# A change to a kernel

A Trainium2 kernel in raw Bass. Each change is traced through the code before it is run; then its result is given, and at the end why.

## The inputs

From the reference program:

~~~python
D_MODEL = 1024
BATCH = 1
SEQ = 1024
DEPTH = 1
PLE_DIM = 256
MLA_HEADS = 4
QK_NOPE_DIM = 128
QK_ROPE_DIM = 64
QK_HEAD_DIM = QK_NOPE_DIM + QK_ROPE_DIM
V_HEAD_DIM = 128
Q_LORA_RANK = 256
KV_LORA_RANK = 128
ROPE_THETA = 10000.0
MLA_WIDTH = MLA_HEADS * V_HEAD_DIM
Q_BLOCK = 128
MLSTM_HEADS = 4
MLSTM_HEAD_DIM = 128
MLSTM_WIDTH = MLSTM_HEADS * MLSTM_HEAD_DIM
CONV_WIDTH = 4
CHUNK = 64
D_MIX = MLA_WIDTH + MLSTM_WIDTH
IN_SIZES = (Q_LORA_RANK, KV_LORA_RANK, QK_ROPE_DIM, MLSTM_WIDTH, MLSTM_WIDTH, MLSTM_WIDTH, MLSTM_WIDTH, MLSTM_HEADS, MLSTM_HEADS)
D_IN = sum(IN_SIZES)
D_FF = ((8 * D_MODEL + 3 * 256 - 1) // (3 * 256)) * 256
EPS = 1e-6
N_MIXERS = 2
POOL_EXPAND = 2
D_POOL = POOL_EXPAND * D_MODEL
POOL_WINDOWS = (2, 4, 8, 16)
N_POOL_GROUPS = len(POOL_WINDOWS)
POOL_GROUP = D_POOL // N_POOL_GROUPS
HEAD_DIM = 64
N_HEADS = D_MODEL // HEAD_DIM
N_KV = 4
HPG = N_HEADS // N_KV
D_ATT = N_HEADS * HEAD_DIM
D_KV = N_KV * HEAD_DIM
N_BRANCH = 3
def setup_inputs(seed=0):
    out = dict(first_inputs(seed))
    for name, value in second_inputs(seed + 1).items():
        if name != "x":
            out[name + "_2"] = value
    return out
def setup_inputs(seed=0):
    import zlib
    import numpy as np
    out = dict(_drawn_inputs(seed))
    spreads = {}
    factors = {'q_norm': 5.979,
     'kv_norm': 3.629,
     'conv_b': 18.407,
     'gate_bias_i': 200.0,
     'ln_g_2': 21.896,
     'ln_b_2': 22.506,
     'pool_scale_2': 73.297,
     'mlstm_norm': 7.061}
    for name, (base, spread) in spreads.items():
        noise = np.random.default_rng([zlib.crc32(name.encode()), seed]).standard_normal(out[name].shape)
        drawn = base * np.exp(spread * noise) if base else spread * noise
        out[name] = __import__('jax').numpy.asarray(drawn.astype(out[name].dtype))
    for name, factor in factors.items():
        out[name] = (out[name] * factor).astype(out[name].dtype)
    return out
~~~

## The kernel

This version passes the check below. Parts that the changes do not touch are left out, as marked.

~~~python
from contextlib import ExitStack
import concourse.bass as bass
from concourse import mybir
F32 = mybir.dt.float32
F32R = mybir.dt.float32r
I32 = mybir.dt.int32
ACT = mybir.ActivationFunctionType
ALU = mybir.AluOpType
AX = mybir.AxisListType
P = 128
S = 1024
D = 1024
HALF = 512
TB = S // P
# ... lines 15 to 19 left out
PLE = 256
HEADS = 4
NOPE, ROPE, VH = 128, 64, 128
# ... lines 23 to 28 left out
FG = DFF // 256
DP = 2048
GROUPS = 4
GW = DP // GROUPS
WINDOWS = (2, 4, 8, 16)
# ... lines 34 to 40 stand in the diff
TWO_PI_B = 0.0019350051879882812
TWO_PI_C = 2.0 * 3.141592653589793 - TWO_PI_A - TWO_PI_B
SMALL = {"allow_slow_non_contiguous": True}
ROUND = 12582912.0
class Chain:
    def __init__(self, sem):
        self.sem, self.at = sem, 0
    def mark(self, instruction):
        instruction.then_inc(self.sem, 1)
        self.at = self.at + 1
    def wait(self, engine):
        engine.wait_ge(self.sem, self.at)
    def do(self, engine, instruction):
        self.mark(instruction)
        self.wait(engine)
def build(nc, a, out):
    ctx = ExitStack()
    with ctx:
        def sem(name):
            return ctx.enter_context(nc.semaphore(name))
        N_DOWN = 7 * (FG // 2) + 2
# ... lines 62 to 67 left out
        A, B, C, E, M = 56 * KB, 120 * KB, 152 * KB, 184 * KB, 200 * KB
        SLOT = [0, 16 * KB, 32 * KB, C, C + 16 * KB]
        S2 = SLOT[2]
        w_hi = [at(f"w_hi{s}", [P, 2048], SLOT[s], F32R) for s in range(5)]
        w_lo = [at(f"w_lo{s}", [P, 2048], SLOT[s] + 8 * KB, F32R) for s in range(5)]
        stage = at("stage", [P, 2, 1024], 48 * KB)
        ident = at("ident", [P, P], M)
# ... lines 75 to 82 left out
        def col(n):
            c = used[0]
            used[0] += n
            assert used[0] <= 304
            return cols[:, c:c + n]
        q_gain, kv_gain = col(2), col(1)
        conv_at = used[0]
        conv_w, conv_b = col(32).rearrange("p (c j) -> p c j", j=CONV), col(8)
        inv_freq, sin_sign = col(1), col(1)
        gate_bias = col(2)
        pool_gain = col(16)
        inv_count = col(HALO)
        stat_a, stat_b, stat_c = col(8), col(8), col(8)
        stat_d, stat_e, stat_f = col(8), col(8), col(8)
        token = col(1)
        u_col, m_prev = col(8), col(8)
        floor_col = cols[:, conv_at:conv_at + HEADS * TB]
        head_gain = cols[:, conv_at + HEADS * TB:conv_at + HEADS * TB + HEADS]
# ... lines 101 to 106 stand in the diff
        junk0 = at("junk0", [P, D], B + 16 * KB)
        u_hi = at("u_hi", [P, KD, S], A, F32R)
# ... lines 109 to 199 left out
        d_hid = [(at(f"d_hid_hi{i}", [P, 2, HALF], A + 8 * KB * i, F32R),
                  at(f"d_hid_lo{i}", [P, 2, HALF], A + 8 * KB * i + 4 * KB, F32R)) for i in range(4)]
        d_w = [(at(f"d_w_hi{i}", [P, 2, HALF], o, F32R), at(f"d_w_lo{i}", [P, 2, HALF], o + 4 * KB, F32R))
# ... lines 203 to 206 left out
        p_nat = at("p_nat", [P, TB, PLE], C)
        p_hi = at("p_hi", [P, 2, S], S2, F32R)
# ... lines 209 to 249 left out
        ps = ctx.enter_context(nc.psum_tensor("ps", [P, 8, HALF], F32))
        psf = ps[:].rearrange("p b n -> p (b n)")
# ... lines 252 to 265 left out
        staged = [sem("staged0"), sem("staged1")]
        parted = [sem("parted0"), sem("parted1")]
# ... lines 268 to 274 left out
        conv_done, latent_ready = map(sem, ("conv_done", "latent_ready"))
        head_w, head_g, heads_in = sem("head_w"), sem("head_g"), sem("heads_in")
# ... lines 277 to 282 stand in the diff
        st_full, mk_full, e_ready, dt_ready, ib_ready, st_ready, mk_nat, kw_ready, qin_ready = map(sem, (
            "st_full", "mk_full", "e_ready", "dt_ready", "ib_ready", "st_ready", "mk_nat", "kw_ready", "qin_ready"))
        num_full, num_taken, cn_full, cn_done = map(sem, (
            "num_full", "num_taken", "cn_full", "cn_done"))
# ... lines 287 to 290 left out
            "msplit_ready", "mix_full", "mix_taken", "mix_used"))
# ... lines 292 to 297 stand in the diff
            "h_summed", "hid_first_stored", "d_hi", "d_lo_pool", "d_lo_dve", "wd_summed"))
# ... lines 299 to 304 left out
        p_in, pt2_full, p_hi_ready, p_split, pp_full, pp_taken = map(sem, (
            "p_in", "ple_t_full", "p_hi_ready", "p_split", "pp_full", "pp_taken"))
# ... lines 307 to 312 left out
        w_hi_ready = sem("w_hi_ready")
# ... lines 314 to 321 left out
        dve_own = Chain(sem("dve_own"))
        act_own = Chain(sem("act_own"))
        T_OUT, T_PLE, T_PG, T_POOL = 10, 14, 15, 19
# ... lines 325 to 336 left out
        def value_cols(s, k):
            hi, lo = (w[s][:].rearrange("p (h k n) -> p h k n", h=2, k=4) for w in (w_hi, w_lo))
# ... lines 339 to 368 left out
        ADDS = 4 * (N_DOWN + 2)
        def pair_stored(c):
            return 32 + 96 * c
        def d_split_by_dve(s):
            return s % 7 in (P6, P5, P3) if s < N_DOWN - 2 else s == N_DOWN - 1
        def d_split_at(s):
            return sum(d_split_by_dve(e) == d_split_by_dve(s) for e in range(s + 1))
        def d_banks(s):
# ... lines 377 to 382 stand in the diff
            return (wd_raw[0], wd_sum[1], wd_raw[2], wd_sum[0], wd_raw[1], wd_raw[3], wd_sum[1])[s % 7]
# ... lines 384 to 387 left out
        OUT_W = DOWN_W + N_DOWN + 7 * POOL_QUADS
        HI_W = N_DOWN + 7 * POOL_QUADS
# ... lines 390 to 412 left out
        def block_hi(q, o):
            return N_DOWN + 7 * q + (FIRST_ORDER.index(o) if q == 0 else o) + 1
# ... lines 415 to 426 left out
        PAIR_A, PAIR_B = slice(0, 64), slice(64, P)
# ... lines 428 to 436 stand in the diff
        TURN_LOW = (6, 8, 14, 16)
# ... lines 438 to 452 left out
        def sp_program(sp):
            def load(t, sources):
                for h in range(2):
                    sp.wait_ge(parted[h], t)
                    src, view = sources(h)
                    sp.dma_start(view, src).then_inc(staged[h], 16)
# ... lines 459 to 469 left out
            for h in range(2):
                sp.dma_start(view[h], src[h]).then_inc(staged[h], 16)
# ... lines 472 to 479 left out
            for h in range(2):
                sp.wait_ge(parted[h], 1)
                view = stage[:, h, :].rearrange("p (k n) -> p k n", k=4)
                rows = k_rows(w_in)[:, 4 * h:4 * h + 4, :]
                sp.dma_start(view[:, :, 0:192], rows[:, :, 256:448]).then_inc(staged[h], 16)
                sp.dma_start(view[:, :, 192:196], rows[:, :, 2496:2500]).then_inc(staged[h], 16)
                sp.dma_start(view[:, :, 224:228], rows[:, :, 2500:2504]).then_inc(staged[h], 16)
# ... lines 487 to 490 left out
            def value_tile(r):
                c0 = 512 * 3 - 64
# ... lines 493 to 501 left out
            def head_weights(h):
                wq, wkv = a["w_uq"][0].rearrange("(k p) n -> p k n", p=P), a["w_ukv"][0]
                half, c0 = ROPE // 2, h * (NOPE + ROPE)
                sp.dma_start(wqn_h[:], wq[:, :, c0:c0 + NOPE]).then_inc(head_w, 16)
# ... lines 506 to 540 left out
            sp.wait_ge(qp_ready, TURN_LOW[HEADS - 1])
            sp.dma_start(post_gain[:], a["attn_post_norm"][0].partition_broadcast(P)).then_inc(gains_in, 16)
            sp.wait_ge(s_full, 8 * HEADS)
# ... lines 544 to 579 left out
            for h in range(2):
                sp.wait_ge(parted[h], T_PLE)
# ... lines 582 to 627 left out
            for s in range(N_DOWN - 6):
# ... lines 629 to 641 left out
                if s == 1:
                    sp.wait_ge(prod_full, 7 * N_QUADS)
                    sp.wait_ge(quad_summed, 4 * N_QUADS)
                    sp.dma_start(p_nat[:], a["p"][0, 0].rearrange("(t p) c -> p t c", p=P)).then_inc(p_in, 16)
# ... lines 646 to 654 left out
            sp.wait_ge(w_split, DOWN_W + N_DOWN - 2)
# ... lines 656 to 673 left out
            for h in range(2):
                sp.wait_ge(parted[h], T_POOL)
# ... lines 676 to 758 left out
        def half(n):
            return slice(n * HALF, (n + 1) * HALF)
        def pool_program(pool):
# ... lines 762 to 780 left out
            own.mark(g.memset(m_prev[:, 0:1], 0.0))
            for t in range(HALO):
                own.mark(g.memset(inv_count[:, t:t + 1], 1.0 / (t + 1)))
            own.mark(g.memset(neg_inv_d, -1.0 / D))
            assert own.at == N_CONSTS
            def part_half(t, slot, staged_at, h):
                pool.wait_ge(staged[h], staged_at)
                if not isinstance(staged_at, int):
                    g.tensor_tensor(token, ones[:, 0:1], ones[:, 0:1], ALU.mult)
                hi, lo = w_hi[slot][:, 1024 * h:1024 * h + 1024], w_lo[slot][:, 1024 * h:1024 * h + 1024]
                pool_hi.do(pool, g.tensor_scalar(hi, stage[:, h, :], 1.0, 0.0, ALU.mult, ALU.add))
                g.tensor_tensor(lo, stage[:, h, :], hi.bitcast(F32), ALU.subtract).then_inc(parted[h], 1)
# ... lines 793 to 800 stand in the diff
            pool_hi.do(pool, g.tensor_scalar(w_hi[0][:, 1024:2048], stage[:, 1, :], 1.0, 0.0, ALU.mult, ALU.add))
            g.tensor_tensor(w_lo[0][:, 0:1024], stage[:, 0, :], w_hi[0][:, 0:1024].bitcast(F32),
                            ALU.subtract).then_inc(parted[0], 1)
            part(1, 1, 64)
            start = pool_hi.at
            with pool.Fori(1, 4, 1) as i:
                pool_hi.at = start + 4 * (i - 1)
                for e in range(2):
                    pool.wait_ge(in_full, 8 * i + 4 * e - 4)
                    part(2 * i + e, e, landed(2 * i + e))
            pool_hi.at = start + 12
            for t in (8, 9):
                pool.wait_ge(in_full, 4 * t)
                part(t, t % 2, landed(t))
# ... lines 815 to 820 left out
            def carried_queries(h, i):
# ... lines 822 to 824 left out
                g.tensor_tensor(q_in[:, i % 2, :], m_queries(h)[:, i * P:(i + 1) * P], inter[:, i % 2, :],
                                ALU.mult).then_inc(qin_ready, 1)
# ... lines 827 to 880 left out
            def split_block(slot, src):
                hi, lo = ring[slot]
                view = (lambda x: x[:].rearrange("p (k n) -> p k n", k=4)) if len(src.shape) == 3 else (lambda x: x[:])
                pool_hi.do(pool, g.tensor_scalar(view(hi), src, 1.0, 0.0, ALU.mult, ALU.add))
                g.tensor_tensor(view(lo), src, view(hi).bitcast(F32), ALU.subtract).then_inc(w_split, 1)
# ... lines 886 to 912 left out
            for i in range(2, FG):
# ... lines 914 to 920 stand in the diff
                    src, (hi, lo) = d_raw[s % 6], d_hid[s % 4]
                    pool.wait_ge(d_hi, s + 1)
# ... lines 923 to 933 stand in the diff
            part(T_PG + 2, 0, landed(T_PG + 2))
            pool.wait_ge(pg_full, 8)
            part(T_PG + 3, 1, landed(T_PG + 3))
            def pool_block_lo(q, o):
                src = pool_block(q, o)
                hi, lo = ring[o]
                pool.wait_ge(w_hi_ready, block_hi(q, o))
                g.tensor_tensor(as_blocks(lo, src), src, as_blocks(hi, src).bitcast(F32), ALU.subtract).then_inc(w_split, 1)
# ... lines 942 to 949 left out
            def out_weight_lo(i, o):
                src, (hi, lo) = w_out_block(o), d_w[(7 * i + o) % 4]
                pool.wait_ge(w_hi_ready, HI_W + 7 * i + o + 1)
                g.tensor_tensor(lo[:], src[:], hi[:].bitcast(F32), ALU.subtract).then_inc(w_split, 1)
            def out_rows_lo(i, o):
                src, (hi, lo) = g_block(o), o_g[(7 * i + o) % 4]
                pool.wait_ge(d_hi, N_DOWN + 7 * i + o + 1)
                g.tensor_tensor(lo[:], src, hi[:].bitcast(F32), ALU.subtract).then_inc(d_lo_pool, 1)
# ... lines 958 to 987 left out
        def pe_program(pe):
            mm, tr = nc.tensor.matmul, nc.tensor.transpose
            def tile_ready(t):
                pe.wait_ge(parted[0], t + 1)
                pe.wait_ge(parted[1], t + 1)
# ... lines 993 to 1081 left out
            def all_values():
                pe.wait_ge(heads_split, 1)
                for t in range(TB):
                    if t < 4:
                        pe.wait_ge(in_taken, 40 + t + 1)
                    else:
                        pe.wait_ge(qp_ready, TURN_READ[0, t // 2 - 2])
# ... lines 1089 to 1093 left out
            def up_queries(h):
# ... lines 1095 to 1097 left out
                for n in range(2):
                    if h == 0:
                        pe.wait_ge(up_taken, TAKEN_V[n])
                    latent_rows(ps[:, n, :], wqn_hi, wqn_lo, slice(0, NOPE), n).then_inc(up_full, 1)
            def up_rotary(pair, n, parts=(0, 1)):
# ... lines 1103 to 1110 left out
                for e in parts:
                    latent_rows(ps[:, turned_bank(pair, n, e), :], wqr_hi, wqr_lo, slice(P * e, P * e + P), n).then_inc(up_full, 1)
            def up_keys(h):
                for n in range(2):
                    if h == 0:
                        pe.wait_ge(up_taken, TAKEN_V[2 + n])
                    elif n == 0:
                        pe.wait_ge(num_taken, 8 * h)
                        pe.wait_ge(cn_done, 8 * h)
# ... lines 1120 to 1139 left out
            def scores(h, s):
                i = Q_ORDER[s]
                blk, o = slice(i * P, (i + 1) * P), score_bank(i)
# ... lines 1143 to 1147 left out
                for c0, c1 in ((0, min(edge, (i + 1) * P)), (edge, (i + 1) * P)):
                    if c0 >= c1:
                        continue
                    cs = slice(c0, c1)
                    passes = ((q_n_hi[:, blk], k_n_hi[:, cs]), (q_n_hi[:, blk], k_n_lo[:, cs]), (q_n_lo[:, blk], k_n_hi[:, cs]),
                              (q_stack[:, blk], k_pe_hi[:, cs]), (q_stack[:, blk], k_pe_lo[h % 2][:, cs]))
                    for j, (q, k) in enumerate(passes):
# ... lines 1155 to 1160 stand in the diff
                if s == 0:
                    pe.wait_ge(dve_head, h + 1)
                else:
                    pe.wait_ge(pt_taken, 8 * h + s)
                for j in range(Q_ORDER[s] + 1):
                    last = tr(psf[:, 1024 + j * P:1024 + (j + 1) * P],
                              probs[:, s % 2, j * P:(j + 1) * P], ident[:])
# ... lines 1168 to 1176 left out
            def chunk_scores(h, i):
                blk = slice(i * P, (i + 1) * P)
                mm(ps[:, 5, 0:P], m_keys(h)[:, blk], m_queries(h)[:, blk], start=True, stop=True).then_inc(st_full, 1)
            def chunk_state(h, i):
                pe.wait_ge(st_ready, 8 * h + i + 1)
                pe.wait_ge(kw_ready, 8 * h + i + 1)
                if i >= 1:
                    pe.wait_ge(qin_ready, 7 * h + i)
                    pe.wait_ge(num_taken, 8 * h + i)
                    pe.wait_ge(cn_done, 8 * h + i)
                last = mm(ps[:, 7, 0:P + 1], s_t[:, i % 2, :], vo[:, i, :], start=True, stop=(i == 0))
                if i >= 1:
                    last = mm(ps[:, 7, 0:P + 1], q_in[:, i % 2, :], state[:], start=False, stop=True)
# ... lines 1190 to 1203 stand in the diff
                    if 1 <= s < TB - 1:
                        values(h, s - 1)
# ... lines 1206 to 1279 left out
            def whole_quad(bank0, slot0, order, first):
                for b in order:
# ... lines 1282 to 1288 left out
                    for k in range(KD):
                        w_h, w_l = ring[slot0 + 2 * c + k // 4]
                        f_h, f_l = f_part[k // 4][n]
                        cs = slice((k % 4) * P, (k % 4 + 1) * P)
# ... lines 1293 to 1327 left out
            def down_blocks(s, hid_s, w_s, i):
# ... lines 1329 to 1331 left out
                if s == 1 and i == 0:
                    pe.wait_ge(hid_ready, 4 * FG)
# ... lines 1334 to 1340 stand in the diff
                three(ps[:, d_banks(s) + i, :], terms, start=not onto, onto=onto).then_inc(down_full, 1)
            for s in range(N_DOWN):
                hid_s = min(s, N_DOWN - 2)
                pe.wait_ge(w_split, DOWN_W + s + 1)
                pe.wait_ge(d_lo_dve if d_split_by_dve(hid_s) else d_lo_pool, d_split_at(hid_s))
                for i in range(4):
                    down_blocks(s, hid_s, s, i)
            pe.wait_ge(d_lo_dve, d_split_at(N_DOWN - 1))
# ... lines 1349 to 1363 stand in the diff
                    pe.wait_ge(rows_split, 32 + 2 * (t - 2) + 2)
                for k in range(KD):
                    b = 4 + 2 * (t % 2) + k // 4
# ... lines 1367 to 1378 stand in the diff
                ts = slice(n * HALF, (n + 1) * HALF)
                terms = [(w_hi[1][:, k * 1024 + m * P:k * 1024 + (m + 1) * P],
                          w_lo[1][:, k * 1024 + m * P:k * 1024 + (m + 1) * P],
                          p_hi[:, k, ts], p_lo[:, k, ts]) for k in range(2)]
                three(ps[:, j % 4, :], terms).then_inc(pp_full, 1)
                if j in H2_AFTER:
                    h2_transposed(H2_AFTER[j])
            def x3_rows(t):
                b = ROW_BANK[t]
                for k in range(KD):
                    last = tr(ps[:, b + k // 4, (k % 4) * P:(k % 4 + 1) * P], x_raw[:, k, t * P:(t + 1) * P], ident[:])
# ... lines 1390 to 1463 left out
            for g in range(GROUPS):
# ... lines 1465 to 1467 left out
                for k in range(4):
                    pe.wait_ge(parted[k // 2], T_POOL + g + 1)
# ... lines 1470 to 1515 left out
        def act_program(act):
# ... lines 1517 to 1551 left out
            def half(n):
                return slice(n * HALF, (n + 1) * HALF)
# ... lines 1554 to 1617 left out
            def copy_values(h):
                if h:
                    act.wait_ge(cn_full, 8 * h)
                f(vo[:, :, 0:P], m_v[:, :, h * P:(h + 1) * P], ACT.Copy).then_inc(mqkv_ready, 1)
            def take_values(t):
                act.wait_ge(up_full, FULL_V + t + 1)
# ... lines 1624 to 1631 stand in the diff
                act.wait_ge(qp_ready, TURN_SUM[h // 2, n])
                if h:
                    act.wait_ge(s_full, 8 * h)
                rows = PAIR_B if h % 2 else PAIR_A
                f(q_stack[rows, half(n)], q_pe[rows, half(n)], ACT.Copy).then_inc(up_taken, 1)
            def take_keys(h):
                for j in (0, 1):
                    act.wait_ge(up_full, FULL_K[h] + j + 1)
                    f(k_n_hi[:, half(j)], ps[:, KEY_BANK[h][j], :], ACT.Copy).then_inc(up_taken, 1)
# ... lines 1641 to 1645 left out
            def take_probs_t(h, s):
                i = Q_ORDER[s]
                act.wait_ge(pt_full, 8 * h + s + 1)
                if s >= 1:
                    act.wait_ge(o_full, 8 * h + s)
                f(probs_t[:, 0:i + 1, :], psf[:, 1024:1024 + (i + 1) * P].rearrange("p (t n) -> p t n", n=P),
                  ACT.Copy).then_inc(pt_taken, 1)
# ... lines 1653 to 1656 left out
            def chunk_weights(h, i):
                act.wait_ge(e_ready, 8 * h + i + 1)
                if i >= 2:
                    act.wait_ge(cn_done, 8 * h + i - 1)
                f(d_t[:, i % 2, :], e_buf[:, i % 2, :], ACT.Exp, bias=u_col[:, i:i + 1]).then_inc(dt_ready, 1)
                f(inter[:, i % 2, :], r_b[:, i * P:(i + 1) * P], ACT.Exp, bias=m_prev[:, i:i + 1]).then_inc(ib_ready, 1)
# ... lines 1663 to 1665 left out
            def head_steps(h):
                for s in range(TB):
# ... lines 1668 to 1676 left out
                    act.wait_ge(nm_ready, 8 * h + s + 1)
# ... lines 1678 to 1685 left out
                    f(dst, rows, ACT.Exp, bias=neg_max[:, i:i + 1], accum_out=row_sum[:, i:i + 1]).then_inc(probs_done, 1)
# ... lines 1687 to 1692 left out
            def finish_head(h):
                act.wait_ge(hvar_ready, h + 1)
                f(sd8, var8, ACT.Sqrt, bias=EPS, scale=1.0 / P).then_inc(act_head, 1)
            act.wait_ge(dve_head, 1)
            take_turned(0, 0)
            chunk_weights(0, 0)
            for t in range(4):
                take_values(t)
            take_turned(0, 1)
            for t in range(4, TB):
                take_values(t)
            take_queries(0)
            take_keys(0)
            take_chunk_rows(0)
            copy_values(0)
            for h in range(HEADS - 1):
# ... lines 1709 to 1721 stand in the diff
                    act.wait_ge(qin_ready, 7 * h + 7)
# ... lines 1723 to 1740 stand in the diff
            finish_head(HEADS - 1)
            take_out(HEADS - 1, TB - 1)
# ... lines 1743 to 1803 left out
            def slot_free(s):
                if s < 4:
                    act.wait_ge(prod_full, quad_full(N_QUADS - 1, (1, 3, 5, 6)[s]))
                else:
                    act.wait_ge(down_full, 4 * (s - 4) + 4)
            for s in range(N_DOWN):
# ... lines 1810 to 1812 left out
                f(d_hid[s % 4][0][:], d_raw[s % 6][:], ACT.Copy).then_inc(d_hi, 1)
                if s >= N_DOWN - 2:
                    act.wait_ge(wd_in[s - (N_DOWN - 2)], 16 * PAIRS + 16)
                elif o in (P1, P2, P3):
# ... lines 1817 to 1823 stand in the diff
                f(stat_b[:, t:t + 1], stat_a[:, t:t + 1], ACT.Sqrt, bias=EPS, scale=1.0 / D).then_inc(row_sd, 1)
            def h2_part(t):
                for j in range(2):
                    act.wait_ge(rows_full, 32 + 2 * t + j + 1)
# ... lines 1828 to 1841 stand in the diff
                f(pp[:, j // 2, half(j % 2)], ps[:, j % 4, :], ACT.Copy).then_inc(pp_taken, 1)
                if j in H2_AFTER:
                    h2_part(H2_AFTER[j])
# ... lines 1845 to 1849 left out
            def take_row(t):
# ... lines 1851 to 1856 left out
                f(x_row[t % 5][:], psf[:, b * HALF:(b + 2) * HALF], ACT.Copy, scale=ALPHA).then_inc(xr_ready, 1)
            def pool_block_hi(q, o):
# ... lines 1859 to 1865 left out
                f(as_blocks(ring[o][0], src), src, ACT.Copy).then_inc(w_hi_ready, 1)
# ... lines 1867 to 1971 left out
            def out_weight_hi(g, o):
# ... lines 1973 to 1978 left out
                f(d_w[(7 * g + o) % 4][0][:], w_out_block(o)[:], ACT.Copy).then_inc(w_hi_ready, 1)
# ... lines 1980 to 2024 left out
        def dve_program(dve):
            v = nc.vector
            own = dve_own
            def half(n):
                return slice(n * HALF, (n + 1) * HALF)
# ... lines 2030 to 2042 left out
            v.tensor_copy(pre_gain[:], psf[:, 2 * HALF:4 * HALF]).then_inc(gain_spread, 1)
# ... lines 2044 to 2052 left out
            v.tensor_tensor(w_lo[0][:, w0], stage[:, 1, :], w_hi[0][:, w0].bitcast(F32), ALU.subtract).then_inc(parted[1], 1)
# ... lines 2054 to 2092 left out
            for c in range(TB):
                cs = slice(c * P, (c + 1) * P)
# ... lines 2095 to 2126 left out
            def turn_queries(pair, n):
                if pair or n:
                    dve.wait_ge(qp_ready, TURN_READ[pair, n] - 1)
# ... lines 2130 to 2132 left out
                v.scalar_tensor_tensor(q_turned[:], ps[:, turned_bank(pair, n, 1), :], QK_SCALE, rot_swapped[:, half(n)],
                                       ALU.mult, ALU.mult).then_inc(qp_ready, 1)
            def sum_turned(pair, n):
                own.wait(dve)
                dve.wait_ge(qp_ready, TURN_READ[pair, n])
                v.tensor_tensor(q_pe[:, half(n)], q_pe[:, half(n)], q_turned[:], ALU.add).then_inc(qp_ready, 1)
            def turned_low(h, n):
                here, there = (PAIR_B, PAIR_A) if h % 2 else (PAIR_A, PAIR_B)
                dve.wait_ge(up_taken, TAKEN_TURN[h][n])
                v.tensor_tensor(q_stack[there, half(n)], q_pe[here, half(n)], q_stack[here, half(n)].bitcast(F32),
                                ALU.subtract).then_inc(qp_ready, 1)
            def split_query(h, n):
                dve.wait_ge(up_taken, TAKEN_Q[h] + n + 1)
                v.scalar_tensor_tensor(q_n_lo[:, half(n)], ps[:, n, :], QK_SCALE, q_n_hi[:, half(n)].bitcast(F32),
                                       ALU.mult, ALU.subtract).then_inc(up_split, 1)
            def split_keys(h):
                for n in range(2):
                    dve.wait_ge(up_taken, TAKEN_K[h] + n + 1)
                    v.tensor_tensor(k_n_lo[:, half(n)], ps[:, KEY_BANK[h][n], :], k_n_hi[:, half(n)].bitcast(F32),
                                    ALU.subtract).then_inc(up_split, 1)
            def split_mix(t, e):
                k, rows = slice(4 * e, 4 * e + 4), mix[:, :, t * P:(t + 1) * P]
# ... lines 2155 to 2157 left out
                v.tensor_tensor(mix_lo[t % 2][:, k, :], rows[:, k, :], mix_hi[t % 2][:, k, :].bitcast(F32),
                                ALU.subtract).then_inc(msplit_ready, 1)
# ... lines 2160 to 2165 stand in the diff
                for s in range(TB):
                    w, i = s % 2, Q_ORDER[s]
# ... lines 2168 to 2189 left out
                    if s == 0:
                        v.tensor_copy(state[:], ps[:, 7, 2 * P:3 * P + 1]).then_inc(cn_done, 1)
                    else:
                        dve.wait_ge(cn_done, 8 * h + s)
                        v.scalar_tensor_tensor(state[:], state[:], inter[:, w, P - 1:P], ps[:, 7, 2 * P:3 * P + 1],
                                               ALU.mult, ALU.add).then_inc(cn_done, 1)
# ... lines 2196 to 2216 left out
            def norm_head(h):
                dve.wait_ge(act_head, h + 2)
                own.do(dve, v.reciprocal(rs8, sd8))
                own.do(dve, v.tensor_tensor(h_scale, rs8, den_inv, ALU.mult))
                scale = h_scale.rearrange("p (t n) -> p t n", n=1).to_broadcast([P, TB, P])
                v.tensor_tensor(h_nat[:, :, 0:P], h_nat[:, :, 0:P], scale, ALU.mult).then_inc(hs_ready, 1)
# ... lines 2223 to 2236 left out
            turned_low(0, 0)
            turned_low(0, 1)
            split_query(0, 0)
            split_query(0, 1)
            split_keys(0)
            for h in range(HEADS - 1):
# ... lines 2243 to 2256 stand in the diff
                    else:
                        sum_turned(1, 0)
# ... lines 2259 to 2267 stand in the diff
            gate_head(HEADS - 1, (5, 6))
            dve.wait_ge(o_taken, 8 * HEADS)
            dve.wait_ge(dve_head, HEADS + 1)
            dve.wait_ge(gains_in, 48)
            def split_f(t):
                for j in range(2):
                    dve.wait_ge(rows_hi, 16 + 2 * t + j + 1)
                    ts = slice((t % 4) * P, (t % 4 + 1) * P)
# ... lines 2276 to 2396 left out
            def d_low(s):
                src, (hi, lo) = d_raw[s % 6], d_hid[s % 4]
                dve.wait_ge(d_hi, s + 1)
                v.tensor_tensor(lo[:], src[:], hi[:].bitcast(F32), ALU.subtract).then_inc(d_lo_dve, 1)
# ... lines 2401 to 2439 left out
            def down_add(s, i):
# ... lines 2441 to 2444 left out
                dve.wait_ge(down_full, added(s, i))
                if (t, n) in written:
                    dve.wait_ge(y_added, written[t, n])
                    v.tensor_tensor(rows, ps[:, d_banks(s) + i, :], rows, ALU.add).then_inc(y_added, 1)
                else:
                    v.tensor_copy(rows, ps[:, d_banks(s) + i, :]).then_inc(y_added, 1)
                written[t, n] = added(s, i)
            def both_add(j):
                i, (t, n) = j % 4, ((4 + j % 4, 1), (j % 4, 1), (4 + j % 4, 0))[j // 4]
                rows = y[:, t, half(n)]
                dve.wait_ge(y_added, max(written[t, n], written[8, i]))
                v.tensor_tensor(rows, rows, y_both[:, i, :], ALU.add).then_inc(u_added, 1)
# ... lines 2457 to 2461 left out
            for s in range(N_DOWN):
                c, o = s // 7, s % 7
                if s == N_DOWN - 1:
                    dve.wait_ge(u_added, 8)
# ... lines 2466 to 2482 left out
            dve.wait_ge(u_added, 12)
# ... lines 2484 to 2489 left out
                                       ALU.mult, ALU.mult).then_inc(h2_normed, 1)
# ... lines 2491 to 2497 stand in the diff
                o = (slice(None), j // 2, half(j % 2))
                v.tensor_tensor(p_lo[o], ps[:, j, :], p_hi[o].bitcast(F32), ALU.subtract).then_inc(p_split, 1)
            def h2_low(t):
                for j in range(2):
                    dve.wait_ge(rows_hi, 32 + 2 * t + j + 1)
                    v.tensor_tensor(h2_lo[:, t, 4 * j:4 * j + 4, :],
# ... lines 2504 to 2513 stand in the diff
                dve.wait_ge(x3_hi_ready, i + 1)
# ... lines 2515 to 2517 left out
            for j in range(16):
# ... lines 2519 to 2522 left out
                o = (slice(None), m, half(n))
# ... lines 2524 to 2677 left out
            def out_rows_low(g, o):
                src, (hi, lo) = g_block(o), o_g[(7 * g + o) % 4]
                dve.wait_ge(d_hi, N_DOWN + 7 * g + o + 1)
                v.tensor_tensor(lo[:], src, hi[:].bitcast(F32), ALU.subtract).then_inc(d_lo_dve, 1)
# ... lines 2682 to 2691 left out
            def out_both_add(j):
# ... lines 2693 to 2695 left out
                v.tensor_tensor(rows, rows, y2_both[:, i, :], ALU.add).then_inc(u_added, 1)
# ... lines 2697 to 2750 left out
            dve.wait_ge(u_added, 24)
# ... lines 2752 to 2804 left out
~~~

## The check

Each version is built for the chip and then run in the instruction-level simulator with its race detector on. The run must end, and the outputs must be finite and agree with the reference within bounds. A version can fail by a data race, a semaphore race, a deadlock, NaN or inf, wrong values, a read of memory that it has not written, or a refusal by the build. The simulator fills memory that was never written with NaN and refuses most reads of bytes that still belong to an earlier tile.

## Change 1, to the kernel above

~~~diff
--- before.py
+++ after.py
@@ -34,7 +34,7 @@
 HALO = 16
 ALPHA = 2.0 ** 0.25
 LN_LAST = 4
-H2_AFTER = {1: 2, 3: 3, 5: 4, 8: 5, 11: 6, 14: 7}
+H2_AFTER = {3: 2, 5: 3, 7: 4, 9: 5, 12: 6, 14: 7}
 KB = 1024
 PI_SAFE = 3.1415925
 TWO_PI_A = 6.28125
@@ -101,6 +101,7 @@
         neg_max, row_sum, row_inv = col(8), col(8), col(8)
         den, den_inv, var8, sd8, rs8, h_scale = col(8), col(8), col(8), col(8), col(8), col(8)
         row_sums, neg_mean, shift, neg_inv_d = col(16), stat_e, stat_f, col(1)
+        last_max = col(1)
         x_nat = at("x_nat", [P, TB, D], C)
         pre_gain = at("pre_gain", [P, D], E)
         gain_row = at("gain_row", [P, D], Z)
@@ -277,6 +278,7 @@
         act_head, dve_head = sem("act_head"), sem("dve_head")
         up_full, up_taken, qp_ready, mqkv_ready = map(sem, (
             "up_full", "up_taken", "qp_ready", "mqkv_ready"))
+        s_half = sem("s_half")
         s_full, nm_ready, probs_done, p_ready = map(sem, (
             "s_full", "nm_ready", "probs_done", "p_ready"))
         pt_full, pt_taken, o_full, o_taken = map(sem, ("pt_full", "pt_taken", "o_full", "o_taken"))
@@ -292,6 +294,7 @@
         gains_in, xblk_in, h1_ready, h1_spilled = map(sem, (
             "gains_in", "xblk_in", "h1_ready", "h1_spilled"))
         sd1_ready, sd2_ready = sem("sd1_ready"), sem("sd2_ready")
+        pg_hi = sem("pg_hi")
         down_full, silu_ready, hid_ready, y_added, u_added = map(sem, (
             "down_full", "silu_ready", "hid_ready", "y_added", "u_added"))
         h_summed, hid_first_stored, d_hi, d_lo_pool, d_lo_dve, wd_summed = map(sem, (
@@ -377,6 +380,11 @@
             return 4 * (s % 2)
         def added(s, i):
             return 4 * s + i + 1 if s < N_DOWN else 4 * N_DOWN + 2 * i + (s - N_DOWN) + 1
+        def landed(t):
+            return 16 * t + 48
+        DOWN_TAIL = (0, 3, 1, 0, 2, 3)
+        def down_slot(s):
+            return s % 4 if s < N_DOWN - 6 else DOWN_TAIL[s - (N_DOWN - 6)]
         def w_down_block(s):
             if s >= N_DOWN - 2:
                 return wd_raw[s - (N_DOWN - 2)]
@@ -428,9 +436,9 @@
         FULL_TURN = {(0, 0): 2, (0, 1): 4, (1, 0): 18, (1, 1): 24}
         FULL_V, FULL_Q, FULL_K = 4, (12, 18, 24, 28), (14, 20, 26, 30)
         FULL_HEAD = (16, 22, 28, 32)
-        TAKEN_TURN = ((1, 6), (15, 16), (21, 24), (27, 28))
+        TAKEN_TURN = ((1, 6), (15, 16), (21, 24), (27, 32))
         TAKEN_V = (2, 3, 4, 5, 7, 8, 9, 10)
-        TAKEN_Q, TAKEN_K = (10, 16, 21, 28), (12, 18, 24, 30)
+        TAKEN_Q, TAKEN_K = (10, 16, 21, 27), (12, 18, 24, 29)
         TAKEN_HEAD = (14, 20, 26, 32)
         TURN_READ = {(0, 0): 1, (0, 1): 3, (1, 0): 9, (1, 1): 12}
         TURN_SUM = {(0, 0): 2, (0, 1): 4, (1, 0): 10, (1, 1): 13}
@@ -793,8 +801,6 @@
             def part(t, slot, staged_at):
                 for h in range(2):
                     part_half(t, slot, staged_at, h)
-            def landed(t):
-                return 16 * t + 48
             pool.wait_ge(staged[0], 16)
             pool_hi.mark(g.tensor_scalar(w_hi[0][:, 0:1024], stage[:, 0, :], 1.0, 0.0, ALU.mult, ALU.add))
             pool.wait_ge(staged[1], 16)
@@ -914,7 +920,7 @@
                 for r in range(2):
                     product_blocks(2 * i + r, r, lambda o: pool.wait_ge(prod_full, 7 * (2 * i + r - 3) + o + 1))
             for s in range(N_DOWN):
-                src, (hi, lo) = w_down_block(s), d_w[s % 4]
+                src, (hi, lo) = w_down_block(s), d_w[down_slot(s)]
                 pool.wait_ge(w_hi_ready, s + 1)
                 g.tensor_tensor(lo[:], src[:], hi[:].bitcast(F32), ALU.subtract).then_inc(w_split, 1)
                 if not d_split_by_dve(s):
@@ -923,11 +929,15 @@
                     g.tensor_tensor(lo[:], src[:], hi[:].bitcast(F32), ALU.subtract).then_inc(d_lo_pool, 1)
             pool.wait_ge(w_split, DOWN_W + N_DOWN)
             part(T_PLE, 1, landed(T_PLE))
+            for h in range(2):
+                pool.wait_ge(pg_hi, h + 1)
+                pool.wait_ge(u_added, 8 + 2 * h)
+                cs = slice(1024 * h, 1024 * h + 1024)
+                g.tensor_tensor(w_lo[0][:, cs], stage[:, h, :], w_hi[0][:, cs].bitcast(F32), ALU.subtract).then_inc(parted[h], 1)
             for t in range(TB):
                 pool.wait_ge(rows_in[t // 4], 48)
                 pool.wait_ge(h2_normed, t + 1)
                 g.tensor_tensor(y[:, t, :], y[:, t, :], h1_in[:, t, :], ALU.add).then_inc(rows_ready, 1)
-            part(T_PG, 0, landed(T_PG))
             pool.wait_ge(pp_full, 16)
             part(T_PG + 1, 1, landed(T_PG + 1))
             pool.wait_ge(pg_full, 4)
@@ -1155,6 +1165,8 @@
                         last = mm(psf[:, o + c0:o + c1], q, k, start=(j == 0), stop=(j == 4))
                         if j == 0 and c1 == (i + 1) * P:
                             mm(psf[:, o + i * P:o + c1], ident_r[:], causal_r[:], start=False, stop=False)
+                    if i == TB - 1 and c0 == 0:
+                        last.then_inc(s_half, 1)
                 last.then_inc(s_full, 1)
             def probs_transposed(h, s):
                 pe.wait_ge(p_ready, 8 * h + s + 1)
@@ -1190,14 +1202,17 @@
                 last.then_inc(num_full, 1)
                 mm(ps[:, 7, 2 * P:3 * P + 1], k_w[:, i % 2, :], vo[:, i, :], start=True, stop=True).then_inc(cn_full, 1)
             def head_steps(h):
-                pe.wait_ge(up_taken, TAKEN_HEAD[h])
+                pe.wait_ge(up_taken, TAKEN_HEAD[h] - (h == HEADS - 1))
                 pe.wait_ge(up_split, 4 * h + 4)
-                pe.wait_ge(qp_ready, TURN_LOW[h])
+                pe.wait_ge(qp_ready, TURN_LOW[h] - (h == HEADS - 1))
                 if h in (1, 2):
                     pe.wait_ge(qp_ready, TURN_READ[1, h - 1])
                 chunk_scores(h, 0)
                 scores(h, 0)
                 pe.wait_ge(mk_nat, 2 * h + 2)
+                if h == HEADS - 1:
+                    pe.wait_ge(up_taken, TAKEN_HEAD[h])
+                    pe.wait_ge(qp_ready, TURN_LOW[h])
                 for s in range(TB):
                     if s + 1 < TB:
                         scores(h, s + 1)
@@ -1334,7 +1349,7 @@
                     pe.wait_ge(quad_summed, 4 * N_QUADS)
                 if s >= 2:
                     pe.wait_ge(y_added, added(s - 2, i))
-                (h_hi, h_lo), (d_hi_, d_lo_) = d_hid[hid_s % 4], d_w[w_s % 4]
+                (h_hi, h_lo), (d_hi_, d_lo_) = d_hid[hid_s % 4], d_w[down_slot(w_s)]
                 onto = s < N_DOWN - 2 and s % 7 in (P2, P3, P4)
                 terms = [(h_hi[:, k, i * P:(i + 1) * P], h_lo[:, k, i * P:(i + 1) * P], d_hi_[:, k, :], d_lo_[:, k, :])
                          for k in range(2)]
@@ -1349,15 +1364,12 @@
             for i in range(4):
                 for e in range(2):
                     down_blocks(N_DOWN + e, N_DOWN - 1, N_DOWN - 2 + e, i)
-            pe.wait_ge(p_in, 16)
-            for c in range(2):
-                for t in range(TB):
-                    b = 2 * c + t // 4
-                    if t % 4 == 0:
-                        pe.wait_ge(y_added, added(N_DOWN + 1, b))
-                    last = tr(ps[:, b, (t % 4) * P:(t % 4 + 1) * P], p_nat[:, t, c * P:(c + 1) * P], ident[:])
-                    if t % 4 == 3:
-                        last.then_inc(pt2_full, 1)
+            def p_transposed(b):
+                pe.wait_ge(y_added, added(N_DOWN + 1, b))
+                for t in range(4):
+                    last = tr(ps[:, b, t * P:(t + 1) * P],
+                              p_nat[:, 4 * (b % 2) + t, (b // 2) * P:(b // 2 + 1) * P], ident[:])
+                last.then_inc(pt2_full, 1)
             def h2_transposed(t):
                 pe.wait_ge(rows_ready, 16 + t + 1)
                 if t >= 2:
@@ -1367,12 +1379,19 @@
                     last = tr(ps[:, b, (k % 4) * P:(k % 4 + 1) * P], y[:, t, k * P:(k + 1) * P], ident[:])
                     if k % 4 == 3:
                         last.then_inc(rows_full, 1)
-            pe.wait_ge(y_added, ADDS)
+            pe.wait_ge(p_in, 16)
+            p_transposed(0)
+            p_transposed(1)
+            p_transposed(2)
+            pe.wait_ge(y_added, added(N_DOWN, 1))
             h2_transposed(0)
+            p_transposed(3)
+            pe.wait_ge(y_added, added(N_DOWN, 3))
             h2_transposed(1)
             tile_ready(T_PLE)
-            pe.wait_ge(p_split, 4)
             for j in range(16):
+                if j < 2:
+                    pe.wait_ge(p_split, 3 + j)
                 m, n = j // 2, j % 2
                 if j >= 4:
                     pe.wait_ge(pp_taken, j - 3)
@@ -1624,8 +1643,8 @@
                 b = V_BANK[t]
                 f(v_first[:, t, :], ps[:, b, 0:P], ACT.Copy)
                 f(v_rest[:, :, t, :], ps[:, b, P:HALF].rearrange("p (h n) -> p h n", h=HEADS - 1), ACT.Copy).then_inc(up_taken, 1)
-            def take_queries(h):
-                for j in (0, 1):
+            def take_queries(h, parts=(0, 1)):
+                for j in parts:
                     act.wait_ge(up_full, FULL_Q[h] + j + 1)
                     f(q_n_hi[:, half(j)], ps[:, j, :], ACT.Copy, scale=QK_SCALE).then_inc(up_taken, 1)
             def take_turned(h, n):
@@ -1709,13 +1728,15 @@
                 head_steps(h)
                 row_squares(h, TB - 1).then_inc(hsq_ready, 1)
                 take_turned(h + 1, 0)
-                if h != 1:
+                if h == 0:
                     take_turned(h + 1, 1)
                 if h == HEADS - 2:
-                    take_queries(h + 1)
+                    take_queries(h + 1, (0,))
+                    finish_head(h)
+                    take_queries(h + 1, (1,))
                     take_probs_t(h, TB - 1)
-                    finish_head(h)
                     take_keys(h + 1)
+                    take_turned(h + 1, 1)
                     take_out(h, TB - 1)
                     take_chunk_rows(h + 1)
                     act.wait_ge(cn_done, 8 * h + 8)
@@ -1723,18 +1744,18 @@
                     chunk_weights(h + 1, 0)
                     copy_values(h + 1)
                     continue
+                take_probs_t(h, TB - 1)
                 finish_head(h)
-                act.wait_ge(cn_done, 8 * h + 8)
-                act.wait_ge(qin_ready, 7 * h + 7)
-                chunk_weights(h + 1, 0)
-                take_probs_t(h, TB - 1)
                 take_queries(h + 1)
                 if h == 1:
                     take_turned(h + 1, 1)
                 take_out(h, TB - 1)
                 take_keys(h + 1)
+                copy_values(h + 1)
                 take_chunk_rows(h + 1)
-                copy_values(h + 1)
+                act.wait_ge(cn_done, 8 * h + 8)
+                act.wait_ge(qin_ready, 7 * h + 7)
+                chunk_weights(h + 1, 0)
             head_steps(HEADS - 1)
             take_probs_t(HEADS - 1, TB - 1)
             row_squares(HEADS - 1, TB - 1).then_inc(hsq_ready, 1)
@@ -1817,7 +1838,14 @@
                     act.wait_ge(wd_in[{P1: 0, P2: 2, P3: 3}[o]], 16 * c + 16)
                 else:
                     act.wait_ge(wd_summed, 4 * c + {P5: 1, P6: 2, P7: 3, P4: 4}[o])
-                f(d_w[s % 4][0][:], w_down_block(s)[:], ACT.Copy).then_inc(w_hi_ready, 1)
+                if s >= 4:
+                    was = max(e for e in range(s) if down_slot(e) == down_slot(s))
+                    act.wait_ge(down_full, 4 * was + 4)
+                f(d_w[down_slot(s)][0][:], w_down_block(s)[:], ACT.Copy).then_inc(w_hi_ready, 1)
+            act.wait_ge(down_full, 4 * (N_DOWN - 3) + 4)
+            for h in range(2):
+                act.wait_ge(staged[h], landed(T_PG))
+                f(w_hi[0][:, 1024 * h:1024 * h + 1024], stage[:, h, :], ACT.Copy).then_inc(pg_hi, 1)
             def h2_norm(t):
                 act.wait_ge(y_added, added(N_DOWN - 1, t) if t < 4 else added(N_DOWN + 1, t - 4))
                 act_own.do(act, f(junk2[:], y[:, t, :], ACT.Square, accum_out=stat_a[:, t:t + 1]))
@@ -1828,14 +1856,17 @@
                     f(h2_hi[:, 4 * j:4 * j + 4, t * P:(t + 1) * P],
                       ps[:, 4 + 2 * (t % 2) + j, :].rearrange("p (k n) -> p k n", k=4),
                       ACT.Copy).then_inc(rows_hi, 1)
-            for t in range(TB - 1):
+            for t in range(TB - 2):
                 h2_norm(t)
-            for j in range(4):
+            for j in range(3):
                 act.wait_ge(pt2_full, j + 1)
                 f(p_hi[:, j // 2, half(j % 2)], ps[:, j, :], ACT.Copy).then_inc(p_hi_ready, 1)
+            h2_part(0)
+            act.wait_ge(pt2_full, 4)
+            f(p_hi[:, 1, half(1)], ps[:, 3, :], ACT.Copy).then_inc(p_hi_ready, 1)
+            h2_part(1)
+            h2_norm(TB - 2)
             h2_norm(TB - 1)
-            h2_part(0)
-            h2_part(1)
             act.wait_ge(down_full, ADDS)
             for j in range(16):
                 act.wait_ge(pp_full, j + 1)
@@ -2160,6 +2191,14 @@
             def row_maxima(h, s):
                 i = Q_ORDER[s]
                 o = score_bank(i)
+                if i == TB - 1:
+                    first_max = ps[:, 5, 2 * P:2 * P + 1]
+                    dve.wait_ge(s_half, h + 1)
+                    own.mark(v.tensor_reduce(first_max, psf[:, o:o + HALF], AX.X, ALU.max, negate=True))
+                    dve.wait_ge(s_full, 8 * h + s + 1)
+                    own.do(dve, v.tensor_reduce(last_max, psf[:, o + HALF:o + (i + 1) * P], AX.X, ALU.max, negate=True))
+                    v.tensor_tensor(neg_max[:, i:i + 1], first_max, last_max, ALU.min).then_inc(nm_ready, 1)
+                    return
                 dve.wait_ge(s_full, 8 * h + s + 1)
                 v.tensor_reduce(neg_max[:, i:i + 1], psf[:, o:o + (i + 1) * P], AX.X, ALU.max, negate=True).then_inc(nm_ready, 1)
             def head_steps(h, late=False):
@@ -2243,14 +2282,14 @@
                 head_steps(h)
                 head_sums(h)
                 turned_low(h + 1, 0)
-                if h != 1:
+                if h == 0:
                     turned_low(h + 1, 1)
                 if h < HEADS - 2:
-                    norm_head(h)
                     turn_queries(1, h)
-                    split_query(h + 1, 0)
                     if h == 1:
                         sum_turned(1, 1)
+                    norm_head(h)
+                    split_query(h + 1, 0)
                     split_query(h + 1, 1)
                     if h == 1:
                         turned_low(2, 1)
@@ -2259,9 +2298,10 @@
                     split_keys(h + 1)
                 else:
                     split_query(h + 1, 0)
+                    norm_head(h)
                     split_query(h + 1, 1)
-                    norm_head(h)
                     split_keys(h + 1)
+                    turned_low(h + 1, 1)
             head_steps(HEADS - 1, late=True)
             head_sums(HEADS - 1, late=True)
             norm_head(HEADS - 1)
@@ -2491,7 +2531,7 @@
             for i in range(4):
                 for e in range(2):
                     down_add(N_DOWN + e, i)
-                if i < 3:
+                if i < 2:
                     post_norm(i)
             for j in range(4):
                 dve.wait_ge(p_hi_ready, j + 1)
@@ -2504,10 +2544,10 @@
                                     ps[:, 4 + 2 * (t % 2) + j, :].rearrange("p (k n) -> p k n", k=4),
                                     h2_hi[:, 4 * j:4 * j + 4, t * P:(t + 1) * P].bitcast(F32),
                                     ALU.subtract).then_inc(rows_split, 1)
-            for t in range(3, TB):
+            for t in range(2, TB):
                 post_norm(t)
-                h2_low(t - 3)
-            for t in range(TB - 3, TB):
+                h2_low(t - 2)
+            for t in range(TB - 2, TB):
                 h2_low(t)
             def x3_low(j):
                 i, m, n = X3_SPLIT.index(j), 2 * (j // 4) + j % 2, (j // 2) % 2
~~~

### Trace

1. Hunks in order.
 - H2_AFTER is renumbered. SBUF column `last_max` and semaphores `s_half` and `pg_hi` are added. `landed` moves outward.
 - `down_slot` remaps the last six `d_w` slots. TAKEN_TURN, TAKEN_Q and TAKEN_K change for head 3.
 - Pool uses `down_slot`. Tile T_PG is now split by ACT (`w_hi[0]`, `pg_hi`) and Pool (`w_lo[0]`, `parted`).
 - PE increments `s_half` in the 1024-column score. Head 3's first score waits for one count less.
 - PE reorders the `p` and `h2` transposes and the first `p_split` waits.
 - ACT and DVE reorder the work between heads. ACT waits on `down_full` before each `d_w` write from s=4 on and reorders the `p_hi`, `h2_part` and `h2_norm` work.
 - DVE splits one row maximum in two, with `first_max` in PSUM bank 5, column 256. One `post_norm` moves.

2. Slots. DFF = 2816, so FG = 11 and N_DOWN = 37. Up to s=30 the slot is s%4: 27→3, 28→0, 29→1, 30→2. The tail is 31→0, 32→3, 33→1, 34→0, 35→2, 36→3. ACT's `was` is 28 for 31, 27 for 32, 29 for 33, 31 for 34, 30 for 35 and 32 for 36. Each wait is `4 * was + 4`, the fourth block of the last reader. For s=34 the wait is 128, which PE reaches from s=31 with data already split, so no cycle appears. Pool's low write follows `w_hi_ready`, and PE reads through the same `down_slot`. Tail steps 37 and 38 read weights 35 and 36 in slots 2 and 3, which nothing later overwrites in this loop.

3. T_PG. ACT waits for `down_full` 4*34+4 = 140, the last reader of slot 0; slot 1's last reader, s=33, ended earlier. It then waits for `staged[h]` at `landed(T_PG)` and writes `w_hi[0]`. Pool waits for `pg_hi` h+1, subtracts, and increments `parted[h]`. The increment stays between T_PLE and T_PG+1, so the count is unchanged. The next stage load waits for that `parted`, after both readers.

4. Does `u_added` 8+2h protect anything? The third `both_add` group is j=8..11 and reads `y_both[:, i]`. If `y_both` shared `w_lo[0]`, half 0 would need 10 and half 1 would need 12. The addresses of `y_both` and of `d_w` are left out. The tail frees both slots 0 and 1, which fits `d_w[1]` under `w_lo[0]`, with `y_both` elsewhere. The overlap is not shown; this stays an open risk.

5. `s_half`. One increment per head, and DVE waits for h+1. The increment sits on the fifth pass of columns 0:512, after all writes to the first bank; the causal matmul is in the second range for i=7. DVE reads only bank o before `s_full`, while PE writes the next bank. The minimum of two negated maxima is the negated maximum. `own.mark` followed by `own.do` waits for both reductions before `tensor_tensor`, whose operands are one PSUM and one SBUF tensor. The output to PSUM is fp32, which is legal.

6. Can `first_max` meet PE in bank 5? `chunk_scores` writes bank 5, columns 0:128. The bytes differ, but the Trainium skill's page on PSUM says two engines collide by bank and quadrant, not by address. The matmul's start flag clears bits rather than data, so the stored maximum survives. The next `chunk_scores` must follow DVE's read of the previous one; whether that read comes after this `row_maxima` depends on the left-out bodies of both loops and on Q_ORDER. No printed line shows an overlap and none excludes it.

7. Head 3 counts in ACT order after 26: turned half 0 is 27, queries 28 and 29, keys 30 and 31, turned half 1 is 32. These match TAKEN_TURN (27,32), TAKEN_Q 27 and TAKEN_K 29. DVE `qp_ready`: head 1's low halves give 7 and 8, pair 1 gives 9 and 10, `turned_low(2,0)` 11, then 12 and 13, `turned_low(2,1)` 14, head 3 gives 15 and 16. PE's first score waits for 31 and 15, so only `q_stack` half 1 is unfinished. That is safe if Q_ORDER[0] is below 4; its value is left out. The full waits stand before `scores(h, 1)`.

8. Cycles between heads. For h=2, DVE needs 28 (query 0), which ACT supplies before `finish_head`; `norm_head` then needs act_head 4, supplied before query 1. DVE reaches `split_query(3,1)` afterwards. `take_turned(3,1)` needs sum count 13 and `s_full` 24, both earlier. For h=0 and 1, ACT's `chunk_weights(h+1,0)` moves after the keys and keeps both waits, `cn_done` 8h+8 and `qin_ready` 7h+7. `copy_values` keeps `cn_full` 8(h+1). In h=1, `take_turned(2,1)` needs 13, which DVE now supplies before `norm_head`. That is earlier than before.

9. PE tail. s=37 uses banks 4..7 and s=38 banks 0..3. `p_transposed(b)` waits for `added(38, b)`, the reader of bank b. `h2_transposed(0)` takes banks 4 and 5 after `added(37, 1)`; `h2_transposed(1)` takes 6 and 7 after `added(37, 3)`. The blocks b→(tiles 4*(b%2).., column b//2) equal the old ones.

10. ACT and DVE tail. `post_norm(0)` and `(1)` occur at i=0,1, so `rows_ready` 17 and 18 do not need `p_split`. ACT copies `p_hi` 0..2, then `h2_part(0)`, which PE has issued after `p_transposed(2)`. Then PE gives the fourth, and ACT copies it before `h2_part(1)`. `h2_norm(6)` and `(7)` follow and feed `post_norm(6)` and `(7)`. `h2_low(0)` follows `post_norm(2)`. At j=3 PE's `h2_transposed(2)` waits for `rows_split` of tile 0, available by then. ACT and PE use one H2_AFTER, so their order agrees.

11. `p_split`. j=0 reads half 0 for k=0,1, which are splits 1 and 3; the wait is 3. j=1 reads half 1, splits 2 and 4; the wait is 4. Banks 0 and 1 have been read by then.

12. Weighing. Slots, counts and the tail all close. The riskiest new access is DVE's write of `first_max` in bank 5 beside `chunk_scores`, followed by Pool's `w_lo[0]` write at `u_added` 8+2h. Both would be data races, but each needs an unseen placement. On the second, slot 0 and slot 1 are released by the `down_full` 140 wait before `pg_hi`. On the first, PE's `chunk_scores` increment and DVE's consumption order can close it. The printed lines establish no fault, so a pass is narrowly the better forecast, with a data race as the alternative.

Verdict before the run: it passes the check (chance of passing: 57 in 100).

### Result

The version failed with a data race.

~~~text
PsumBankConflict: PSUM bank conflict (core 0): DVE WRITE(ps) and the earlier PE WRITE(ps) both use PSUM bank 5, partitions 0-31, and nothing orders them: the earlier instruction is PE instruction #1235 and engine DVE is only synchronized with PE instructions through #1226.
Prior Instruction I-3682 :  PE Matmult out=[dt.float32@ps_set+2560:[[4096, 128], [1, 128]]] in=[dt.float32@m_qk_94_set+128:[[8192, 128], [1, 128]], dt.float32@m_qk_94_set+4224:[[8192, 128], [1, 128]]] start_tensor_calc=True stop_tensor_calc=True tile_size=(128, 128) tile_position=(0, 0)  update:S[st_full]++1
Current Instruction I-14775 : DVE TensorReduce wait:S[s_half]>=1 out=[dt.float32@ps_set+2816:[[4096, 128], [1, 1]]] in=[dt.float32@ps_set:[[4096, 128], [1, 512]]] op=AluOpType.max axis=AxisListType.X negate=True  update:S[dve_own]++1
~~~

## Trying a fix

Step 6 found it. DVE's `s_half` reduction writes `first_max` at 2816, bank 5 column 256; PE #1235, at 2560 reading `m_qk` block 1, is `chunk_scores(0, 1)`, beyond synchronized #1226. The partial maximum can be stored outside PSUM; its own `neg_max` column serves without space.

~~~diff
--- before.py
+++ after.py
@@ -2193,5 +2193,5 @@
                 o = score_bank(i)
                 if i == TB - 1:
-                    first_max = ps[:, 5, 2 * P:2 * P + 1]
+                    first_max = neg_max[:, i:i + 1]
                     dve.wait_ge(s_half, h + 1)
                     own.mark(v.tensor_reduce(first_max, psf[:, o:o + HALF], AX.X, ALU.max, negate=True))
~~~

DVE no longer writes bank 5 here, and `own.do` still orders both reductions before the in-place minimum, after which alone `nm_ready` rises. The early write now follows `s_half`; the previous head's ACT read of that column should be ordered by the waits in front of the score matmuls, likely among the left-out lines. No count or space changes. A hidden race at Pool's `u_added` 8+2h or elsewhere in the tail remains the main risk. Chance of passing: 80 in 100.

The patched version passed the check.

The run passed with the one-line patch, which was not run on a chip. It cures the fault: the reduction's output is now the SBUF column `neg_max[:, i:i + 1]`, and no order was added. The split maximum and its early start on `s_half` stay, so nothing is given up. The run met no fault at Pool's `u_added` waits. That the previous head's ACT read is ordered by waits among the left-out lines was the forecast's guess, marked likely; the run reported no race there.

## Why change 1 failed

The rule that decides is on the Trainium skill's PSUM page: two engines are kept apart by bank × 32-partition quadrant, and separate columns of one bank give no protection. Before the change the whole row maximum waited for `s_full` and went to `neg_max` in SBUF, so this reduction had no access to the bank of `chunk_scores` and needed no order with it.

On a chip, by the PSUM page, overlap in time raises `PSUM_COLLISION`, and a colliding VectorE write is mostly dropped, leaving `first_max` stale. Not run there.

The trace in hindsight. Step 6 named the right bank and rule, and asked the right question: whether DVE's read of the previous scores, which the next `chunk_scores` must follow, comes after this `row_maxima`. Only then would that order protect the new write, and the run showed that it does not. The printed code gave grounds for doubt: `chunk_scores` has no wait inside it, and the reduction starts after `dve.wait_ge(s_half, h + 1)`, an increment placed before PE's second column range. A wait that early covers none of the PE work that follows.

Step 5 checked the score bank that DVE reads, not the bank that it writes. Its remark that fp32 output to PSUM is legal was true but did not settle ordering.

Step 12 then weighed the open conflict as a pass. Its second risk, Pool's `w_lo[0]` write at `u_added` 8+2h, is unchanged in the patched version, which met no fault there. The slot and semaphore counts of steps 2, 7 and 11 recount correctly.

To carry over. When a change gives a VectorE instruction a PSUM output, list every TensorE write and every ScalarE access to the output's bank and quadrants, and require an order with each one, before or after; disjoint columns give no protection. A wait on an earlier semaphore does not by itself order what is issued after the increment.
